# A change to a kernel

A Trainium2 kernel in Tile. Each change is traced through the code before it is run; then its result is given, and at the end why.

## The inputs

From the reference program:

~~~python
D_MODEL = 1024
BATCH = 1
SEQ = 256
DEPTH = 2
N_A_LAYERS = DEPTH // 2
N_B_LAYERS = DEPTH - N_A_LAYERS
DN_HEADS = 8
DN_HEAD_K = 128
DN_HEAD_V = 128
DN_CONV = 4
DN_CHUNK = 64
DN_KEY_WIDTH = DN_HEADS * DN_HEAD_K
DN_VAL_WIDTH = DN_HEADS * DN_HEAD_V
DN_QKV_WIDTH = 2 * DN_KEY_WIDTH + DN_VAL_WIDTH
DN_IN_WIDTH = DN_QKV_WIDTH + DN_VAL_WIDTH + 2 * DN_HEADS
NSA_HEADS = 16
NSA_KV_GROUPS = 4
NSA_HEAD_DIM = 64
NSA_REP = NSA_HEADS // NSA_KV_GROUPS
NSA_WIDTH = NSA_HEADS * NSA_HEAD_DIM
N_BRANCH = 3
CMP_BLOCK = 32
CMP_STRIDE = 16
CMP_HIDDEN = 128
SEL_BLOCK = 64
SEL_TOPK = 16
WINDOW = 512
Q_BLOCK = 128
FORCED_SCORE = 1.0e4
NSA_IN_WIDTH = NSA_WIDTH + N_BRANCH * NSA_WIDTH + N_BRANCH * NSA_HEADS
SHARED_KV_WIDTH = N_BRANCH * 2 * NSA_KV_GROUPS * NSA_HEAD_DIM
ROPE_THETA = 10000.0
NORM_EPS = 1e-6
DEEPNORM_ALPHA = (2.0 * DEPTH) ** 0.25
DEEPNORM_BETA = (8.0 * DEPTH) ** -0.25
kernel_name = 'yoco_gdn_nsa_deepnorm_hybrid'
~~~

The reference program's inputs, by name, type and shape:

~~~text
x: float32 [1, 256, 1024]
a_w_in: float32 [1, 1024, 4112]
a_conv_w: float32 [1, 4, 3072]
a_a_log: float32 [1, 8]
a_dt_bias: float32 [1, 8]
a_norm_w: float32 [1, 128]
a_w_out: float32 [1, 1024, 1024]
a_ln_w: float32 [1, 1024]
a_ln_b: float32 [1, 1024]
s_w_kv: float32 [1024, 1536]
s_pe_k: float32 [32, 64]
s_pe_v: float32 [32, 64]
s_w1_k: float32 [32, 64, 128]
s_w2_k: float32 [128, 64]
s_w1_v: float32 [32, 64, 128]
s_w2_v: float32 [128, 64]
b_w_in: float32 [1, 1024, 4144]
b_w_out: float32 [1, 1024, 1024]
b_ln_w: float32 [1, 1024]
b_ln_b: float32 [1, 1024]
~~~

## The kernel

This version passes the check below. Parts that the changes do not touch are left out, as marked.

~~~python
import math
from contextlib import ExitStack
import numpy as np
import concourse.bass as bass
import concourse.tile as tile
from concourse import mybir
from concourse._compat import with_exitstack
F32 = mybir.dt.float32
F32R = mybir.dt.float32r
BF16 = mybir.dt.bfloat16
AF = mybir.ActivationFunctionType
ALU = mybir.AluOpType
AX = mybir.AxisListType
PSUM = bass.MemoryType.PSUM
P = 128
T = 256
D = 1024
NH = 8
SQRT2 = float((2.0 * 2) ** 0.25)
EPS = 1e-6
UNIT = 129 * 128
NRAW, NSPL, AHEAD, NPOOL, NWARM = 3, 8, 4, 320, 10
UNITS = "001101101101101101011111"
FA = [1] * 26
FB = [1] * 26
NEG = -1e30
C_ID, C_TRI, C_SUF, C_M16, C_BLK, NCON_A = 0, 128, 256, 384, 512, 520
C_CM0, C_CM1, C_ROW, C_BD, C_ROPE, C_KC, NCON_B = 0, 272, 544, 548, 552, 1064, 1192
def make_consts():
    c = np.zeros((P, NCON_A), np.float32)
    p = np.arange(P)[:, None]
    f = np.arange(P)[None, :]
    c[:, C_ID:C_ID + P] = p == f
    c[:, C_TRI:C_TRI + P] = p <= f
    c[:, C_SUF:C_SUF + P] = p > f
    c[:, C_M16:C_M16 + P] = (p // 32 == f // 32) & (p % 32 < 16) & (f % 32 >= 16)
    c[:, C_BLK:C_BLK + 8] = p // 16 == np.arange(8)[None, :]
    ca = c
    c = np.zeros((P, NCON_B), np.float32)
    cm = np.where(f <= p, np.float32(0), np.float32(NEG))
    n = np.arange(16)[None, :]
    for off, t in ((C_CM0, p), (C_CM1, p + P)):
        c[:, off:off + P] = cm
        c[:, off + P:off + 2 * P] = cm
        c[:, off + 256:off + 272] = np.where((n < 15) & (16 * n + 31 <= t), np.float32(0), np.float32(NEG))
    c[:, C_ROW:C_ROW + 1] = p >= 31
    c[:32, C_BD:C_BD + 2] = p[:32] // 16 == np.arange(2)[None, :]
    half = 32
    inv = (10000.0 ** (-np.arange(half, dtype=np.float64) / half)).astype(np.float32)
    def tab(pos):
        ang = pos.astype(np.float32)[:, None] * inv[None, :]
        co, si = np.cos(ang).astype(np.float32), np.sin(ang).astype(np.float32)
        return np.concatenate([co, co], 1), np.concatenate([-si, si], 1)
    for t in range(2):
        co, si = tab(np.arange(P) + t * P)
        s = np.float32(64 ** -0.5)
        for i, a in enumerate((co * s, si * s, co, si)):
            o = C_ROPE + (t * 4 + i) * 64
            c[:, o:o + 64] = a
    co, si = tab(np.minimum(np.arange(16) * 16 + 31, 255))
    for i, a in enumerate((co, si)):
        a = np.concatenate([a.T, a.T], 0)
        c[:, C_KC + i * 64:C_KC + (i + 1) * 64] = np.tile(a, (1, 4))
    return ca, c
@with_exitstack
def trunk(ctx: ExitStack, tc: tile.TileContext, I: dict, out: bass.AP, dbg=None):
    nc = tc.nc
    V, S, G, PE = nc.vector, nc.scalar, nc.gpsimd, nc.tensor
    cp = ctx.enter_context(tc.tile_pool(name="cp", bufs=1))
    ring = ctx.enter_context(tc.tile_pool(name="ring", bufs=4))
    xp_ = ctx.enter_context(tc.tile_pool(name="xp", bufs=1))
    sm = ctx.enter_context(tc.tile_pool(name="sm", bufs=2))
    dr = ctx.enter_context(tc.tile_pool(name="dr", bufs=1, space=bass.MemoryType.DRAM))
    ph = ExitStack()
    pj = ph.enter_context(tc.tile_pool(name="pj", bufs=3, space=PSUM))
    pg = ph.enter_context(tc.tile_pool(name="pg", bufs=5, space=PSUM))
    b8 = ph.enter_context(tc.tile_pool(name="b8", bufs=7))
    b4 = ph.enter_context(tc.tile_pool(name="b4", bufs=3))
    wk = ph.enter_context(tc.tile_pool(name="wk", bufs=3))
    def big(name, shape, dt=F32):
        return b8.tile(shape, dt, tag="b8", name=name)
    def xtile(tag, name, dt=F32R, shape=(P, 8, T)):
        return xp_.tile(list(shape), dt, tag=tag, name=name)
    def bank(name):
        return pg.tile([P, 512], F32, tag="pg", name=name)
    def pjb(name):
        return pj.tile([P, 512], F32, tag="pj", name=name)
    def dump(name, ap):
        if dbg is not None and name in dbg:
            nc.sync.dma_start(dbg[name], ap)
    order = ([("wqkv", i) for i in range(24)] + [("wz", i) for i in range(8)] +
             [("wo", i) for i in range(8)] + [("skv", i) for i in range(4, 12)] +
             [("skv", i) for i in range(0, 4)] + [("bq", i) for i in range(4)] +
             [("w1", i) for i in range(4)] + [("bq", i) for i in range(4, 8)] +
             [("bz", i) for i in range(24)] + [("bo", i) for i in range(8)])
    index = {k: i for i, k in enumerate(order)}
    raws, splits = {}, {}
    state = {"l": 0, "s": 0}
    def load_to(n):
        while state["l"] < min(n, len(order)):
            k = order[state["l"]]
            t = ring.tile([P, 1024], F32, tag="raw", name=f"raw_{k[0]}_{k[1]}", bufs=NRAW)
            nc.sync.dma_start(t, I[k[0]][k[1]])
            raws[k] = t
            state["l"] += 1
    def split_to(n):
        while state["s"] < min(n, len(order)):
# ... lines 108 to 113 left out
            h = ring.tile([P, 1024], F32R, tag="whi", name=f"hi_{k[0]}_{k[1]}", bufs=NSPL)
            l = ring.tile([P, 1024], F32R, tag="wlo", name=f"lo_{k[0]}_{k[1]}", bufs=NSPL)
# ... lines 116 to 118 left out
            splits[k] = (h, l)
    def get(k):
        split_to(index[k] + AHEAD)
        return raws[k] if k[0] == "w1" else splits[k]
    def fm_part(ps, k, half, ah, al_):
        wh, wl = get(k)
        wh = wh.rearrange("p (k f) -> p k f", k=8)
        wl = wl.rearrange("p (k f) -> p k f", k=8)
        for kt in range(4 * half, 4 * half + 4):
            PE.matmul(ps[:, 0:T], wh[:, kt, :], ah[:, kt, :], start=kt == 0, stop=False)
            PE.matmul(ps[:, 0:T], wh[:, kt, :], al_[:, kt, :], start=False, stop=False)
            PE.matmul(ps[:, 0:T], wl[:, kt, :], ah[:, kt, :], start=False, stop=kt == 7)
    def proj_fm(k, ah, al_, name):
        ps = pjb(name)
        for half in range(2):
            fm_part(ps, k, half, ah, al_)
        return ps
    def tm_part(ps, k, part, t, ah, al_):
        wh, wl = get(k)
        wh = wh.rearrange("p (k f) -> p k f", k=2)
        wl = wl.rearrange("p (k f) -> p k f", k=2)
        tt = slice(t * P, (t + 1) * P)
        for k4 in range(2):
            kt = part * 2 + k4
            PE.matmul(ps, ah[:, kt, tt], wh[:, k4, :], start=kt == 0, stop=False)
            PE.matmul(ps, al_[:, kt, tt], wh[:, k4, :], start=False, stop=False)
            PE.matmul(ps, ah[:, kt, tt], wl[:, k4, :], start=False, stop=kt == 7)
    fills = []
    def fill(n):
        for _ in range(n):
            while fills and fills.pop(0)():
                pass
    def add_tm(w, c, ts_, ah, al_, done):
        pst = {}
        def unit(part, t):
            if part == 0:
                pst[t] = pjb(f"p{w}{c}{t}")
            tm_part(pst[t], (w, 4 * c + part), part, t, ah, al_)
            if part == 3:
                done(c, t, pst[t])
        for part in range(4):
            for t in ts_:
                fills.append(lambda part=part, t=t: unit(part, t))
    xT = xtile("x1", "xT", F32)
    wba = cp.tile([P, 8, 16], F32, name="wba")
# ... lines 164 to 167 left out
    al = cp.tile([P, 2, NH], F32, name="al")
    nc.scalar.dma_start(al, I["al"].partition_broadcast(P))
    con = cp.tile([P, NCON_A], F32, name="con")
    nc.gpsimd.dma_start(con, I["ca"])
    cw = cp.tile([P, 24, 4], F32, name="cw")
    nc.gpsimd.dma_start(cw, I["cw"])
    load_to(2)
    nw = cp.tile([P, 1], F32, name="nw")
# ... lines 176 to 178 left out
    ones = cp.tile([P, 1], F32, name="ones")
    V.memset(ones, 1.0)
    mhalf = cp.tile([P, 16], F32, name="mhalf")
    G.memset(mhalf, -0.5)
    phalf = cp.tile([P, 16], F32, name="phalf")
    G.memset(phalf, 0.5)
    xh = xtile("xh", "xh")
    xl = xtile("xl", "xl")
    for q in range(4):
        c = slice(2 * q, 2 * q + 2)
        S.copy(xh[:, c, :], xT[:, c, :])
        V.tensor_tensor(xl[:, c, :], xT[:, c, :], xh[:, c, :].bitcast(F32), op=ALU.subtract)
    gps = bank("gps")
    warm = wk.tile([P, 512], BF16, tag="dg", name="warm", bufs=2)
# ... lines 193 to 199 left out
    ba = wk.tile([16, T], F32, tag="sq", name="ba", bufs=2)
# ... lines 201 to 204 left out
    ea = cp.tile([P, NH], F32, name="ea")
    S.activation(ea, al[:, 0, :], AF.Exp)
    beta = cp.tile([P, 2, NH], F32, name="beta")
# ... lines 208 to 210 left out
    s_ = cp.tile([P, 2, NH], F32, name="s_")
    V.tensor_tensor(s_, lg[:, :, 1, :], al[:, 1:2, :].to_broadcast([P, 2, NH]), op=ALU.add)
    na = cp.tile([P, 2, NH], F32, name="na")
    V.tensor_scalar(na, s_, -1.0, None, op0=ALU.mult)
    V.tensor_tensor(na, na, s_, op=ALU.min)
    e_ = cp.tile([P, 2, NH], F32, name="e_")
    S.activation(e_, na, AF.Exp)
    y_ = cp.tile([P, 2, NH], F32, name="y_")
# ... lines 219 to 221 left out
    y2 = cp.tile([P, 2, NH], F32, name="y2")
    V.tensor_tensor(y2, y_, y_, op=ALU.mult)
    po = cp.tile([P, 2, NH], F32, name="po")
# ... lines 225 to 230 left out
    g = cp.tile([P, 2, NH], F32, name="g")
# ... lines 232 to 236 left out
    gc = cp.tile([P, 24], F32, name="gc")
    def decay():
        PE.matmul(cps[:, 0:16], tri, g.rearrange("p t h -> p (t h)"), start=True, stop=True)
        PE.matmul(cps[:, 16:24], con[:, C_SUF:C_SUF + P], g[:, 0, :], start=True, stop=True)
        V.tensor_copy(gc, cps[:, 0:24])
        for q in range(2):
            hs = slice(4 * q, 4 * q + 4)
            rows = [bank(f"gr{q}{t}") for t in range(2)]
            for t in range(2):
                for h in range(4):
                    u = t * NH + 4 * q + h
                    PE.transpose(rows[t][:, h * P:(h + 1) * P], gc[:, u:u + 1].to_broadcast([P, P]), ident)
            r3 = [r.rearrange("p (h i) -> p h i", h=4) for r in rows]
            def col(o):
                return gc[:, o + 4 * q:o + 4 * q + 4, None].to_broadcast([P, 4, P])
            V.tensor_tensor(E1[:, hs, 0:P], r3[0], col(0), op=ALU.subtract)
            V.tensor_tensor(E1[:, hs, P:T], r3[1], col(16), op=ALU.add)
            V.tensor_tensor(E2[:, hs, :], r3[1], col(8), op=ALU.subtract)
            for e in (E1[:, hs, 0:P], E2[:, hs, :]):
                G.affine_select(e, e, pattern=[[0, 4], [1, P]], base=0, channel_multiplier=-1,
                                compare_op=ALU.is_ge, fill=NEG)
        for q in range(2):
            hs = slice(4 * q, 4 * q + 4)
            S.activation(E1[:, hs, :], E1[:, hs, :], AF.Exp)
            S.activation(E2[:, hs, :], E2[:, hs, :], AF.Exp)
    E1 = big("E1", [P, NH, T])
    E2 = b4.tile([P, NH, P], F32, tag="b4", name="E2")
    def conv_silu(ps, hd, dst=None):
        y = wk.tile([P, T], F32, tag="cv", name=f"cv{hd}", bufs=6)
        xs = wk.tile([P, T], F32, tag="xs", name=f"xs{hd}", bufs=3)
        S.copy(xs, ps[:, 0:T])
        S.activation(y, ps[:, 0:T], AF.Copy, scale=cw[:, hd, 3:4])
        for i in (2, 1, 0):
            s = 3 - i
            V.scalar_tensor_tensor(y[:, s:], xs[:, 0:T - s], cw[:, hd, i:i + 1], y[:, s:],
                                   op0=ALU.mult, op1=ALU.add)
        S.activation(y if dst is None else dst, y, AF.Silu)
        return y
    kf = big("kf", [P, NH, T])
    MT1 = big("MT1", [P, NH, T])
    MT2 = b4.tile([P, NH, P], F32, tag="b4", name="MT2")
    AT1, AT2 = E1, E2
    ssk = cp.tile([P, NH, 2], F32, name="ssk")
    sb = cp.tile([P, NH, 2], F32, name="sb")
    nk = cp.tile([P, NH, 2], F32, name="nk")
    scrM = dr.tile([2 * NH * UNIT], F32, name="scrM")
    scrX = dr.tile([2, P, 256], F32, name="scrX")
    def diag_ap(t):
        return bass.AP(tensor=t.tensor, offset=t.offset, ap=[[16 * 128 + 16, 128], [128, 16], [1, 16]])
    def post_k(h):
        kk = bank(f"kk{h}")
        PE.matmul(kk[:, 0:T], kf[:, h, 0:P], kf[:, h, :], start=True, stop=True)
        PE.matmul(kk[:, T:T + P], kf[:, h, P:T], kf[:, h, P:T], start=True, stop=True)
        for t in range(2):
            dg = wk.tile([P, P], F32, tag="dg", name=f"dg{h}{t}", bufs=2)
            V.tensor_tensor_reduce(out=dg, in0=kk[:, t * T:t * T + P], in1=ident, scale=1.0, scalar=0.0,
                                   op0=ALU.mult, op1=ALU.add, accum_out=ssk[:, h, t:t + 1])
        V.tensor_scalar_add(ssk[:, h, :], ssk[:, h, :], EPS)
        G.tensor_tensor(nk[:, h, :], ssk[:, h, :], phalf[:, 0:2], op=ALU.pow)
        V.reciprocal(sb[:, h, :], ssk[:, h, :])
        V.tensor_tensor(sb[:, h, :], sb[:, h, :], beta[:, :, h], op=ALU.mult)
        V.scalar_tensor_tensor(MT1[:, h, :], kk[:, 0:T], sb[:, h, 0:1], E1[:, h, :], op0=ALU.mult, op1=ALU.mult)
        V.scalar_tensor_tensor(MT2[:, h, :], kk[:, T:T + P], sb[:, h, 1:2], E2[:, h, :],
                               op0=ALU.mult, op1=ALU.mult)
        if h % 4 == 3:
            for t in range(2):
                src = MT1[:, h - 3:h + 1, 0:P] if t == 0 else MT2[:, h - 3:h + 1, :]
                d = bass.AP(tensor=scrM.tensor, offset=scrM.offset + (t * NH + h - 3) * UNIT,
                            ap=[[128, 128], [UNIT, 4], [1, 128]])
                nc.gpsimd.dma_start(d, src)
    Vt = big("Vt", [P, 2, NH, P])
    vfs = {}
    def post_v(h):
        vt = bank(f"vt{h}")
        for t in range(2):
            PE.transpose(vt[:, t * P:(t + 1) * P], vfs[h][:, t * P:(t + 1) * P], ident)
        for t in range(2):
            S.activation(Vt[:, t, h, :], vt[:, t * P:(t + 1) * P], AF.Copy, scale=nk[:, h, t:t + 1])
    for h in range(NH):
        ps = proj_fm(("wqkv", 2 * h), xh, xl, f"pv{h}")
        if h == 0:
            decay()
        else:
            post_k(h - 1)
        vfs[h] = conv_silu(ps, 2 * NH + h)
        ps = proj_fm(("wqkv", 2 * h + 1), xh, xl, f"pk{h}")
        if h:
            post_v(h - 1)
        conv_silu(ps, h, kf[:, h, :])
    ya = wk.tile([P, 2, 16, 16], F32, tag="Y", name="ya", bufs=4)
    yb = wk.tile([P, 2, 16, 16], F32, tag="Y", name="yb", bufs=4)
    Bd, Xs, XsT, fs_ = ya[:, 0], ya[:, 1], yb[:, 0], yb[:, 1]
    G.memset(Xs, 0.0)
    for r in range(16):
        G.memset(Xs[:, r, r:r + 1], 1.0)
    Xc = wk.tile([P, 2, 16, 16], F32, tag="Y", name="Xc", bufs=4)
    X = [None, None]
    blk = con[:, C_BLK:C_BLK + 8]
    m16 = con[:, C_M16:C_M16 + P][:, None, :].to_broadcast([P, NH, P])
    Ms, Ys = [None, None], {}
    lo, hi = slice(0, 64), slice(64, 128)
    def inv_substitute():
        nc.gpsimd.dma_start(Bd, diag_ap(scrM))
        for r in range(15):
            n = 15 - r
            tm = fs_
            V.tensor_tensor(tm[:, 0:n, 0:r + 1], Bd[:, r, r + 1:16].unsqueeze(2).to_broadcast([P, n, r + 1]),
                            Xs[:, r:r + 1, 0:r + 1].to_broadcast([P, n, r + 1]), op=ALU.mult)
            V.tensor_tensor(Xs[:, r + 1:16, 0:r + 1], Xs[:, r + 1:16, 0:r + 1], tm[:, 0:n, 0:r + 1],
                            op=ALU.subtract)
        V.tensor_copy(XsT, Xs.rearrange("p a b -> p b a"))
        nc.gpsimd.dma_start(scrX[0], Xs.rearrange("p a b -> p (a b)"))
        nc.gpsimd.dma_start(scrX[1], XsT.rearrange("p a b -> p (a b)"))
        for m in range(2):
            nc.gpsimd.dma_start(Xc[:, m], bass.AP(tensor=scrX.tensor, offset=scrX.offset + m * P * 256,
                                                  ap=[[16, 128], [2048, 16], [1, 16]]))
    def inv_expand(t):
        X[t] = big(f"X{t}", [P, 2, NH, P])
        for m in range(2):
            xo = X[t][:, m].rearrange("p u (b i) -> p u b i", b=8)
            V.tensor_tensor(xo, Xc[:, m, t * 8:(t + 1) * 8, None, :].to_broadcast([P, 8, 8, 16]),
                            blk[:, None, :, None].to_broadcast([P, 8, 8, 16]), op=ALU.mult)
        Ms[t] = b4.tile([P, NH, P], F32, tag="b4", name=f"Ms{t}")
        G.tensor_tensor(Ms[t], MT1[:, :, 0:P] if t == 0 else MT2, m16, op=ALU.mult)
    def inv_y16(t, q):
        yp = bank(f"yp{t}{q}")
        for h in range(4):
            PE.matmul(yp[:, h * P:(h + 1) * P], Ms[t][:, 4 * q + h, :], X[t][:, 0, 4 * q + h, :],
                      start=True, stop=True)
        Ys[t, q] = wk.tile([P, 4, P], F32, tag="Y", name=f"Y{t}{q}", bufs=4)
        S.copy(Ys[t, q].rearrange("p a b -> p (a b)"), yp)
    def inv_x16(t, q):
        Y = Ys[t, q]
        x1p = bank(f"x1p{t}{q}")
        x2p = bank(f"x2p{t}{q}")
        for h in range(4):
            PE.matmul(x1p[:, h * P:(h + 1) * P], X[t][:, 1, 4 * q + h, :], Y[:, h, :], start=True, stop=True)
            PE.matmul(x2p[:, h * P:(h + 1) * P], Y[:, h, :], X[t][:, 1, 4 * q + h, :], start=True, stop=True)
        for m, pp in ((0, x1p), (1, x2p)):
            xx = X[t][:, m, 4 * q:4 * q + 4, :].rearrange("p a b -> p (a b)")
            V.tensor_tensor(xx, xx, pp, op=ALU.subtract)
    def inv_y32(t):
        yp = bank(f"y32{t}")
        for h in range(NH):
            for b in range(2):
                l_, h_ = slice(64 * b, 64 * b + 32), slice(64 * b + 32, 64 * b + 64)
                M_ = MT1[l_, h, h_] if t == 0 else MT2[l_, h, h_]
                PE.matmul(yp[h_, h * 32:(h + 1) * 32], M_, X[t][l_, 0, h, l_], start=True, stop=True)
        Ys[t, 2] = wk.tile([P, NH, 32], F32, tag="Y", name=f"Y32{t}", bufs=4)
        for b in range(2):
            h_ = slice(64 * b + 32, 64 * b + 64)
            S.copy(Ys[t, 2][h_].rearrange("p a b -> p (a b)"), yp[h_, 0:256])
    def inv_x32(t):
        Y = Ys[t, 2]
        xp = bank(f"x32{t}")
        for h in range(NH):
            for b in range(2):
                l_, h_ = slice(64 * b, 64 * b + 32), slice(64 * b + 32, 64 * b + 64)
                PE.matmul(xp[h_, h * 32:(h + 1) * 32], X[t][h_, 1, h, h_], Y[h_, h, :], start=True, stop=True)
                PE.matmul(xp[l_, h * 32:(h + 1) * 32], Y[h_, h, :], X[t][h_, 1, h, h_], start=True, stop=True)
        for b in range(2):
            l_, h_ = slice(64 * b, 64 * b + 32), slice(64 * b + 32, 64 * b + 64)
            S.mul(X[t][h_, 0, :, l_], xp[h_, 0:256].rearrange("p (a b) -> p a b", a=8), -1.0)
            V.tensor_scalar(X[t][l_, 1, :, h_], xp[l_, 0:256].rearrange("p (a b) -> p a b", a=8), -1.0, None,
                            op0=ALU.mult)
    def inv_y64(t):
        yp = bank(f"y64{t}")
        for h in range(NH):
            M_ = MT1[lo, h, hi] if t == 0 else MT2[lo, h, hi]
            PE.matmul(yp[hi, h * 64:(h + 1) * 64], M_, X[t][lo, 0, h, lo], start=True, stop=True)
        Ys[t, 3] = wk.tile([P, NH, 64], F32, tag="Y", name=f"Y64{t}", bufs=4)
        S.copy(Ys[t, 3][hi].rearrange("p a b -> p (a b)"), yp[hi, :])
    def inv_x64(t):
        xp = bank(f"x64{t}")
        for h in range(NH):
            PE.matmul(xp[lo, h * 64:(h + 1) * 64], Ys[t, 3][hi, h, :], X[t][hi, 1, h, hi], start=True, stop=True)
        V.tensor_scalar(X[t][lo, 1, :, hi], xp[lo, :].rearrange("p (a b) -> p a b", a=8), -1.0, None, op0=ALU.mult)
    sqp = cps
    qfs = {}
    def post_q(h):
        qf = qfs[h]
        sq = wk.tile([P, T], F32, tag="sq", name=f"sq{h}", bufs=2)
        S.activation(sq, qf, AF.Square)
        qk = bank(f"qk{h}")
        PE.matmul(qk[:, 0:T], kf[:, h, 0:P], qf, start=True, stop=True)
        PE.matmul(qk[:, T:T + P], kf[:, h, P:T], qf[:, P:T], start=True, stop=True)
        for t in range(2):
            PE.matmul(sqp[:, 32 + t * 8 + h:33 + t * 8 + h], sq[:, t * P:(t + 1) * P], ones, start=True, stop=True)
        V.scalar_tensor_tensor(AT1[:, h, :], qk[:, 0:T], sb[:, h, 0:1], E1[:, h, :], op0=ALU.mult, op1=ALU.mult)
        V.scalar_tensor_tensor(AT2[:, h, :], qk[:, T:T + P], sb[:, h, 1:2], E2[:, h, :],
                               op0=ALU.mult, op1=ALU.mult)
    steps = {2: [lambda: inv_expand(0)], 3: [lambda: inv_expand(1), lambda: inv_y16(0, 0)],
             4: [lambda: inv_y16(0, 1), lambda: inv_x16(0, 0), lambda: inv_y16(1, 0)],
             5: [lambda: inv_x16(0, 1), lambda: inv_y16(1, 1), lambda: inv_x16(1, 0)],
             6: [lambda: inv_y32(0), lambda: inv_x16(1, 1), lambda: inv_x32(0)],
             7: [lambda: inv_y32(1), lambda: inv_y64(0), lambda: inv_x32(1)]}
    for h in range(NH):
        ps = proj_fm(("wqkv", 16 + h), xh, xl, f"pq{h}")
        if h == 0:
            post_k(NH - 1)
            inv_substitute()
        else:
            post_q(h - 1)
        if h == 1:
            post_v(NH - 1)
        qfs[h] = conv_silu(ps, NH + h)
        for f in steps.get(h, ()):
            f()
    dump("MT1", MT1)
    zs = xtile("x1", "zs", F32, (P, 2, D))
    def z_done(c, t, ps):
        S.activation(zs[:, t, c * 512:(c + 1) * 512], ps, AF.Silu)
    for c in range(2):
        add_tm("wz", c, (0, 1), xh, xl, z_done)
    lnp = {}
    def load_ln(nm, t):
        lnp[nm] = t
        nc.gpsimd.dma_start(t, I[nm].partition_broadcast(P))
    Z1 = Vt
    ops = {}
    def s_z1(q):
        zp = bank(f"z1p{q}")
        for h in range(4):
            PE.matmul(zp[:, h * P:(h + 1) * P], X[0][:, 1, 4 * q + h, :], Vt[:, 0, 4 * q + h, :],
                      start=True, stop=True)
        S.copy(Z1[:, 0, 4 * q:4 * q + 4, :].rearrange("p a b -> p (a b)"), zp)
    def s_lp(q):
        lp = bank(f"lp{q}")
        for h in range(4):
            PE.matmul(lp[:, h * P:(h + 1) * P], MT1[:, 4 * q + h, P:T], Z1[:, 0, 4 * q + h, :], start=True, stop=True)
        v2 = Vt[:, 1, 4 * q:4 * q + 4, :].rearrange("p a b -> p (a b)")
        V.tensor_tensor(v2, v2, lp, op=ALU.subtract)
    def s_z2(q):
        zp = bank(f"z2p{q}")
        for h in range(4):
            PE.matmul(zp[:, h * P:(h + 1) * P], X[1][:, 1, 4 * q + h, :], Vt[:, 1, 4 * q + h, :],
                      start=True, stop=True)
        S.copy(Z1[:, 1, 4 * q:4 * q + 4, :].rearrange("p a b -> p (a b)"), zp)
    def s_o1(q):
        op = ops[0, q] = bank(f"o1{q}")
        for h in range(4):
            PE.matmul(op[:, h * P:(h + 1) * P], AT1[:, 4 * q + h, 0:P], Z1[:, 0, 4 * q + h, :], start=True, stop=True)
    def s_o2(q):
        op = ops[1, q] = bank(f"o2{q}")
        for h in range(4):
            c = slice(h * P, (h + 1) * P)
            PE.matmul(op[:, c], AT1[:, 4 * q + h, P:T], Z1[:, 0, 4 * q + h, :], start=True, stop=False)
            PE.matmul(op[:, c], AT2[:, 4 * q + h, :], Z1[:, 1, 4 * q + h, :], start=False, stop=True)
    rr, ogs = {}, {}
    epsq = cp.tile([P, 2, NH], F32, name="epsq")
    def rms(t, q):
        sq = wk.tile([P, 4, P], F32, tag="Y", name=f"osq{t}{q}", bufs=4)
        S.activation(sq.rearrange("p a b -> p (a b)"), ops[t, q], AF.Square)
        ms = sm.tile([P, 4], F32, tag="ms", name=f"ms{t}{q}")
        V.tensor_reduce(ms, sq, axis=AX.X, op=ALU.add)
        V.scalar_tensor_tensor(ms, ms, 1.0 / 128, epsq[:, t, 4 * q:4 * q + 4], op0=ALU.mult, op1=ALU.add)
        rr[t, q] = sm.tile([P, 4], F32, tag="r", name=f"r{t}{q}", bufs=4)
        G.tensor_tensor(rr[t, q], ms, mhalf[:, 0:4], op=ALU.pow)
    def gate(t, q):
        og = ogs[t, q] = wk.tile([P, 4, P], F32, tag="Y", name=f"og{t}{q}", bufs=4)
        for h in range(4):
            c = (4 * q + h) * P
            V.scalar_tensor_tensor(og[:, h, :], ops[t, q][:, h * P:(h + 1) * P], rr[t, q][:, h:h + 1],
                                   zs[:, t, c:c + P], op0=ALU.mult, op1=ALU.mult)
    def out_t(t, q):
        tp = bank(f"otp{t}{q}")
        for h in range(4):
            PE.transpose(tp[:, h * P:(h + 1) * P], ogs[t, q][:, h, :], ident)
        oh = oTh[:, 4 * q:4 * q + 4, t * P:(t + 1) * P]
        tp3 = tp.rearrange("p (a b) -> p a b", a=4)
        S.activation(oh, tp3, AF.Copy, scale=nw)
        V.scalar_tensor_tensor(oTl[:, 4 * q:4 * q + 4, t * P:(t + 1) * P], tp3, nw, oh.bitcast(F32),
                               op0=ALU.mult, op1=ALU.subtract)
    fill(1)
    post_q(NH - 1)
    V.tensor_scalar(epsq, sqp[:, 32:48].rearrange("p (t h) -> p t h", t=2), EPS, EPS * 128,
                    op0=ALU.add, op1=ALU.mult)
    inv_x64(0)
    inv_y64(1)
    fill(1)
    s_z1(0)
    s_z1(1)
    inv_x64(1)
    fill(1)
    s_lp(0)
    s_lp(1)
    s_o1(0)
    fill(2)
    s_z2(0)
    s_z2(1)
    rms(0, 0)
    fill(2)
    s_o2(0)
    rms(1, 0)
    fill(2)
    gate(0, 0)
    gate(1, 0)
    s_o1(1)
    rms(0, 1)
    fill(2)
    oTh = big("oTh", [P, 8, T], F32R)
    oTl = big("oTl", [P, 8, T], F32R)
    out_t(0, 0)
    s_o2(1)
    rms(1, 1)
    fill(2)
    out_t(1, 0)
    fill(4)
    xt_ = big("xtok", [P, 2, D])
    nc.scalar.dma_start(xt_, I["xtok"])
    lna = big("lna", [P, 2, D])
    load_ln("alw", lna[:, 0, :])
    load_ln("alb", lna[:, 1, :])
    gate(0, 1)
    gate(1, 1)
    dump("Z", Z1)
    def residual_ln(pst, xin, t, w, b, dst):
        st = sm.tile([P, 2, 6], F32, tag="st", name=f"st_{w}{t}")
        for c in range(2):
            cc = slice(c * 512, (c + 1) * 512)
            V.scalar_tensor_tensor(dst[:, cc], xin[:, cc], SQRT2, pst[c], op0=ALU.mult, op1=ALU.add)
            V.bn_stats(st[:, c, :], dst[:, cc])
        mv = sm.tile([P, 2], F32, tag="mv", name=f"mv_{w}{t}")
        V.bn_aggr(mv, st.rearrange("p a b -> p (a b)"))
        V.tensor_scalar_add(mv[:, 1:2], mv[:, 1:2], EPS)
        G.tensor_tensor(mv[:, 1:2], mv[:, 1:2], mhalf[:, 0:1], op=ALU.pow)
        for c in range(2):
            cc = slice(c * 512, (c + 1) * 512)
            V.scalar_tensor_tensor(dst[:, cc], dst[:, cc], mv[:, 0:1], lnp[w][:, cc], op0=ALU.subtract, op1=ALU.mult)
            V.scalar_tensor_tensor(dst[:, cc], dst[:, cc], mv[:, 1:2], lnp[b][:, cc], op0=ALU.mult, op1=ALU.add)
    def transpose_split(src, t, q, dh, dl, nb):
        tp = nb(f"tp_{dh.name}{t}{q}")
        for h in range(4):
            PE.transpose(tp[:, h * P:(h + 1) * P], src(4 * q + h), ident)
        tp3 = tp[:, 0:512].rearrange("p (a b) -> p a b", a=4)
        oh = dh[:, 4 * q:4 * q + 4, t * P:(t + 1) * P]
        S.copy(oh, tp3)
        V.tensor_tensor(dl[:, 4 * q:4 * q + 4, t * P:(t + 1) * P], tp3, oh.bitcast(F32), op=ALU.subtract)
    x1 = xtile("x1", "x1", F32, (P, 2, D))
    x1h = xtile("xh", "x1h")
    x1l = xtile("xl", "x1l")
    po_ = {}
    def o_done(c, t, ps):
        po_[t, c] = ps
        if c == 1:
            residual_ln([po_[t, 0], po_[t, 1]], xt_[:, t, :], t, "alw", "alb", x1[:, t, :])
# ... lines 583 to 590 left out
    for q in range(2):
        transpose_split(lambda k: x1[:, 0, k * P:(k + 1) * P], 0, q, x1h, x1l, bank)
    dump("x1", x1)
    ph.close()
    ph = ctx.enter_context(ExitStack())
    pj = ph.enter_context(tc.tile_pool(name="pjb", bufs=2, space=PSUM))
    ps_ = ph.enter_context(tc.tile_pool(name="ps", bufs=2, space=PSUM))
    pt_ = ph.enter_context(tc.tile_pool(name="pt", bufs=1, space=PSUM))
    b8 = ph.enter_context(tc.tile_pool(name="b8b", bufs=2))
    wk = ph.enter_context(tc.tile_pool(name="wkb", bufs=2))
    cb = wk.tile([P, NCON_B], F32, name="cb", bufs=1)
    nc.gpsimd.dma_start(cb, I["cb"])
    w2 = wk.tile([P, 320], F32, name="w2", bufs=1)
    nc.gpsimd.dma_start(w2, I["w2"])
    wg = wk.tile([P, 8, P], F32, tag="zz0", name="wg", bufs=1)
    G.memset(wg[:, :, 48:P], 0.0)
    nc.gpsimd.dma_start(wg[:, :, 0:48], I["bg"])
    def sbank(name):
        return ps_.tile([P, 2, 512], F32, tag="s", name=name)
    def tbank(name):
        return pt_.tile([P, 512], F32, tag="t", name=name)
    def obank(name):
        return pt_.tile([P, 512], F32, tag="o", name=name)
    def rope(src, n, t, which, name):
# ... lines 615 to 617 left out
        A = wk.tile([P, n, 64], F32, tag="ra", name=f"ra{name}", bufs=6)
        B = wk.tile([P, n, 64], F32, tag="ra", name=f"rb{name}", bufs=6)
# ... lines 620 to 624 left out
        for q in range(n // 4):
            HL = wk.tile([P, 4, 2, 64], F32R, tag="hl", name=f"hl{name}{q}", bufs=3)
# ... lines 627 to 631 left out
    kh = wk.tile([P, 4, 528], F32R, name="kh", bufs=1)
    kl = wk.tile([P, 4, 528], F32R, name="kl", bufs=1)
    vt_ = wk.tile([P, 2, 2, 4, 65], F32, name="vtok", bufs=1)
# ... lines 635 to 638 left out
    def kv_done(c, t, ps):
        kind = c - 1
        S.copy(vt_[:, kind, t, :, 0:64], ps[:, 256:512].rearrange("p (a d) -> p a d", d=64))
        HL, = rope(ps[:, 0:256], 4, t, 2, f"k{kind}{t}")
        kq.append((kind, t, HL))
    def k_post():
        kind, t, HL = kq.pop(0)
        tp = tbank(f"ktp{kind}{t}")
        for g_ in range(4):
            PE.transpose(tp[:, g_ * P:(g_ + 1) * P], HL[:, g_, :], ident)
        tp3 = tp.rearrange("p (a b) -> p a b", a=4)
        c0 = t * 272 + kind * P
        c = slice(c0, c0 + P)
        S.copy(kh[0:64, :, c], tp3[0:64])
        V.tensor_copy(kh[64:128, :, c], tp3[0:64])
        S.copy(kl[0:64, :, c], tp3[64:128])
        V.tensor_copy(kl[64:128, :, c], tp3[64:128])
# ... lines 656 to 659 left out
    for q in range(2):
        transpose_split(lambda k: x1[:, 1, k * P:(k + 1) * P], 1, q, x1h, x1l, tbank if q else obank)
    k_post()
    fill(4)
# ... lines 664 to 667 left out
    C2 = wk.tile([P, 2, 8, 5, 16], F32, tag="zz3", name="C2", bufs=1)
    G.memset(C2[:, :, :, 4, :], 0.0)
    for a, nm in enumerate(("pek", "pev")):
        pe_ = sm.tile([P, 16], F32, tag="pe", name=nm)
# ... lines 672 to 674 left out
    for a in range(2):
        for gp in range(2):
            ps = proj_fm(("skv", 2 * a + gp), x1h, x1l, f"pc{a}{gp}")
            pv = ps[:, 0:T].rearrange("p (n m c) -> p m n c", n=16, m=8, c=2)
            for g2 in range(2):
                src = pv[64 * g2:64 * g2 + 64]
                S.copy(C2[0:64, a, :, 2 * gp + g2, :], src[:, :, :, 0])
                V.tensor_copy(C2[64:128, a, :, 2 * gp + g2, :], src[:, :, :, 1])
            if kq:
                k_post()
    hid = wk.tile([P, 2, 4, 16], F32, name="hid", bufs=1)
    G.memset(hid, 0.0)
    vbd = wk.tile([32, 4, 2, 65], F32, name="vbd", bufs=1)
    bd = cb[0:32, C_BD:C_BD + 2]
    def compress(a):
        w1 = [get(("w1", 2 * a + n0)).rearrange("p (m h) -> p m h", m=8) for n0 in range(2)]
        hp = tbank(f"hp{a}") if a else obank(f"hp{a}")
        for m in range(16):
            n0 = m // 8
            PE.matmul(hp[:, 0:75], w1[n0][:, m % 8, :], C2[:, a, m % 8, :, n0:n0 + 15], start=m == 0, stop=m == 15)
        hb = sm.tile([P, 1], F32, tag="hb", name=f"hb{a}")
        V.tensor_copy(hb, hp[:, 60:61])
        S.activation(hid[:, a, :, 0:15], hp[:, 0:60].rearrange("p (g n) -> p g n", g=4), AF.Silu, bias=hb)
    def compressed_k():
# ... lines 699 to 702 left out
        kc = sm.tile([P, 64], F32, tag="kc", name="kc")
        kc2 = sm.tile([P, 64], F32, tag="kc2", name="kc2")
# ... lines 705 to 710 left out
    def compressed_v():
        vcp = tbank("vcp")
        for g_ in range(4):
            hr = sm.tile([P, 2, 16], F32, tag="hr", name=f"hr{g_}")
            G.tensor_copy(hr, hid[:, 1, g_:g_ + 1, :].to_broadcast([P, 2, 16]))
            PE.matmul(vcp[0:32, g_ * 64:(g_ + 1) * 64], hr.rearrange("p a b -> p (a b)"), w2[:, 256:320],
                      start=True, stop=True)
        for g_ in range(4):
            V.tensor_tensor(vbd[:, g_, :, 0:64], vcp[0:32, None, g_ * 64:(g_ + 1) * 64].to_broadcast([32, 2, 64]),
                            bd[:, :, None].to_broadcast([32, 2, 64]), op=ALU.mult)
        G.tensor_copy(vbd[:, :, :, 64], bd[:, None, :].to_broadcast([32, 4, 2]))
    qT = [b8.tile([P, 8, T], F32R, tag="b8", name=f"qT{i}") for i in range(2)]
    qq = []
    def q_done(c, t, ps):
        for q, HL in enumerate(rope(ps, 8, t, 0, f"q{c}{t}")):
            qq.append((c, t, q, HL))
    def q_post():
        c, t, q, HL = qq.pop(0)
        tp = tbank(f"qtp{c}{t}{q}")
        for h in range(4):
            PE.transpose(tp[:, h * P:(h + 1) * P], HL[:, h, :], ident)
        S.copy(qT[c][:, 4 * q:4 * q + 4, t * P:(t + 1) * P], tp.rearrange("p (a b) -> p a b", a=4))
    zz = {}
    def bz_done(c, t, ps):
        i = 2 * t + c // 3
        if i not in zz:
            zz[i] = wk.tile([P, 1536], F32, tag=f"zz{i}", name=f"zz{i}", bufs=1)
        zdone.add((c, t))
        th = wk.tile([P, 512], F32, tag="ra", name=f"th{c}{t}", bufs=6)
        S.activation(th, ps, AF.Tanh, scale=0.5)
        V.scalar_tensor_tensor(zz[i][:, (c % 3) * 512:(c % 3 + 1) * 512], th, 1.0, ps, op0=ALU.add, op1=ALU.mult)
    def zview(t, c0, n):
        i, o = c0 // 1536, c0 % 1536
        return zz[2 * t + i][:, o:o + n]
# ... lines 745 to 768 left out
    def need_z(t, cols):
        while not all((c, t) in zdone for c in range(-(-cols // 512))):
            fill(1)
# ... lines 772 to 774 left out
    wgh = wk.tile([P, 8, P], F32R, tag="zz2", name="wgh", bufs=1)
    wgl = wk.tile([P, 8, P], F32R, tag="zz1", name="wgl", bufs=1)
    S.copy(wgh, wg)
    V.tensor_tensor(wgl, wg, wgh.bitcast(F32), op=ALU.subtract)
    gt = cp.tile([P, 2, 48], F32, name="gt")
# ... lines 780 to 784 left out
    gf = sm.tile([48, T], F32, tag="gf", name="gf", bufs=1)
# ... lines 786 to 797 left out
    order1 = [(1, h) for h in range(16)]
    units = [order0.pop(0) if k == "0" else order1.pop(0) for k in UNITS]
    S_, PT_, PTT, PC, PCT = {}, {}, {}, {}, {}
    cnt = {"n": 0}
    def scores(u):
        t, h = u
        sp = S_[u] = sbank(f"s{t}{h}")
        for j in range(2):
            hh = h + j if t == 0 else h
            lq = qT[hh // 8][:, hh % 8, t * P:(t + 1) * P]
            n = 272 if t == 0 or j == 0 else 256
            c0 = 272 if t == 1 and j == 1 else 0
            for i, kk in enumerate((kh, kl)):
                PE.matmul(sp[:, j, 0:n], lq, kk[:, hh // 4, c0:c0 + n], start=i == 0, stop=i == 1)
    def softmax(u):
        t, h = u
        sp = S_[u]
        cm = cb[:, C_CM0:C_CM0 + 272] if t == 0 else cb[:, C_CM1:C_CM1 + 272]
        if t == 0:
            V.tensor_tensor(sp[:, :, 0:272], sp[:, :, 0:272], cm[:, None, :].to_broadcast([P, 2, 272]), op=ALU.add)
        else:
            V.tensor_tensor(sp[:, 1, 0:256], sp[:, 1, 0:256], cm[:, 0:256], op=ALU.add)
            V.tensor_tensor(sp[:, 0, 256:272], sp[:, 0, 256:272], cm[:, 256:272], op=ALU.add)
        mx = sm.tile([P, 6], F32, tag="mx", name=f"mx{t}{h}", bufs=4)
        pt = PT_[u] = wk.tile([P, 2, 2, P], F32, tag="hl", name=f"pt{t}{h}", bufs=3)
        if t == 0 or h % 2 == 0:
            PC[t, h] = wk.tile([P, 2, 16], F32, tag="Pc", name=f"Pc{t}{h}", bufs=4)
        Pc = PC[t, h - h % 2]
        s4 = sp[:, :, 0:256].rearrange("p j (b k) -> p j b k", b=2)
        if t == 0:
            V.tensor_reduce(mx[:, 0:4].rearrange("p (j b) -> p j b", j=2), s4, axis=AX.X, op=ALU.max, negate=True)
            V.tensor_reduce(mx[:, 4:6], sp[:, :, 256:272], axis=AX.X, op=ALU.max, negate=True)
            for j in range(2):
                for b in range(2):
                    S.activation(pt[:, j, b, :], s4[:, j, b, :], AF.Exp, bias=mx[:, 2 * j + b:2 * j + b + 1])
                S.activation(Pc[:, j, :], sp[:, j, 256:272], AF.Exp, bias=mx[:, 4 + j:5 + j])
        else:
            V.tensor_reduce(mx[:, 0:2], s4.rearrange("p j b k -> p b j k"), axis=AX.XY, op=ALU.max, negate=True)
            V.tensor_reduce(mx[:, 4:5], sp[:, 0, 256:272], axis=AX.X, op=ALU.max, negate=True)
# ... lines 837 to 839 left out
    def transposes(u):
# ... lines 841 to 846 left out
        PT = PTT[u] = wk.tile([P, 2, 2, P], F32, tag="ra", name=f"PT{t}{h}", bufs=6)
        (S.copy if cnt["n"] % 2 else V.tensor_copy)(PT.rearrange("p a b c -> p (a b c)"), tp)
        cnt["n"] += 1
        if t == 0 or h % 2:
# ... lines 851 to 853 left out
            PCT[t, h] = wk.tile([32, P], F32, tag="PcT", name=f"PcT{t}{h}", bufs=2)
            S.copy(PCT[t, h], c)
    def readout(t, h):
# ... lines 857 to 860 left out
        for r in range(2):
            PT = PTT[0, h] if t == 0 else PTT[1, h + r]
            for b in range(2):
                if t == 0:
                    PE.matmul(o3[:, r, 1 + b, :], PT[:, r, b, :], vt_[:, b, 0, g_, :], start=True, stop=True)
                else:
                    for j in range(2):
                        PE.matmul(o3[:, r, 1 + b, :], PT[:, j, b, :], vt_[:, b, j, g_, :], start=j == 0, stop=j == 1)
        PE.matmul(o3[:, :, 0, :], PCT[t, h], vbd[:, g_, :, :], start=True, stop=True)
        rc = sm.tile([P, 2, 3], F32, tag="rc", name=f"rc{t}{h}")
        V.reciprocal(rc, o3[:, :, :, 64])
        V.tensor_tensor(rc, rc, gt[:, t, h * 3:h * 3 + 6].rearrange("p (r b) -> p r b", b=3), op=ALU.mult)
        W = wk.tile([P, 2, 3, 64], F32, tag="W", name=f"W{t}{h}", bufs=2)
# ... lines 874 to 882 left out
    def merge(t, k0, n, nb):
        tp = nb(f"tp_b{t}{k0}")
        for k in range(n):
            PE.transpose(tp[:, k * P:(k + 1) * P], zview(t, (k0 + k) * 384, 128), ident)
        tp3 = tp[:, 0:n * P].rearrange("p (a b) -> p a b", a=n)
        oh = bT[0][:, k0:k0 + n, t * P:(t + 1) * P]
        S.copy(oh, tp3)
        V.tensor_tensor(bT[1][:, k0:k0 + n, t * P:(t + 1) * P], tp3, oh.bitcast(F32), op=ALU.subtract)
        return True
    def bo_unit(t, c, part):
        if part == 0:
            pb_[t, c] = pjb(f"pbo{c}{t}")
        tm_part(pb_[t, c], ("bo", 4 * c + part), part, t, *bT)
        if part == 3 and c == 1:
            residual_ln([pb_[t, 0], pb_[t, 1]], x1[:, t, :], t, "blw", "blb", x1[:, t, :])
            nc.sync.dma_start(out[t * P:(t + 1) * P, :], x1[:, t, :])
    def add_bo(t, pairs):
        for c, part in pairs:
            fills.append(lambda c=c, part=part: bo_unit(t, c, part))
    ready = []
    def advance():
        if cnt["t0"] == 8:
            cnt["t0"] = 0
            cnt["bo"] = 1
            while fills:
                fill(1)
            bT.extend((xtile("xh", "bTh"), xtile("xl", "bTl")))
            split_to(len(order))
            for nm in ("blw", "blb"):
                load_ln(nm, ring.tile([P, D], F32, tag="raw", name=nm, bufs=NRAW))
            fills.append(lambda: merge(0, 0, 4, tbank))
            fills.append(lambda: merge(0, 4, 4, obank))
            add_bo(0, [(c, part) for c in range(2) for part in range(4)])
        while cnt["bo"] and ready:
            g_ = ready.pop(0)
            fills.insert(min(1, len(fills)), lambda g_=g_: merge(1, 2 * g_, 2, obank))
            add_bo(1, [(0, g_), (1, g_)])
    cnt.update(t0=0, bo=0)
    n = len(units)
    for i in range(n + 2):
        fill(FA[i])
        if i < n:
            scores(units[i])
        fill(FB[i])
        if 1 <= i <= n:
            transposes(units[i - 1])
        if i < n:
            softmax(units[i])
        if i >= 2:
            t, h = units[i - 2]
            if t == 0 or h % 2:
                readout(t, h - h % 2)
                if t == 0:
                    cnt["t0"] += 1
                elif h % 4 == 3:
                    ready.append(h // 4)
                advance()
    while fills:
        fill(1)
def _fm(w, cols, n):
    a = w[:, cols].reshape(8, P, n, P)
    return np.ascontiguousarray(a.transpose(2, 1, 0, 3)).reshape(n, P, 1024)
def _tm(w, cols, n):
    a = w[:, cols].reshape(4, 2, P, n, 512)
    return np.ascontiguousarray(a.transpose(3, 0, 2, 1, 4)).reshape(4 * n, P, 1024)
def layout(inp):
    A = {k: np.asarray(v) for k, v in inp.items()}
    x = A["x"][0]
    w = A["a_w_in"][0]
    r = np.arange
    o = {}
    o["xT"] = x.T.reshape(8, P, T).transpose(1, 0, 2)
    o["xtok"] = x.reshape(2, P, D).transpose(1, 0, 2)
    vk = [r(b + P * h, b + P * h + P) for h in range(NH) for b in (2048, 1024)]
    o["wqkv"] = _fm(w, np.concatenate(vk + [r(1024)]), 24)
    o["wz"] = _tm(w, r(3072, 4096), 2)
    o["wba"] = w[:, 4096:4112].reshape(8, P, 16).transpose(1, 0, 2)
    cw = A["a_conv_w"][0].reshape(4, 24, P)
    cw = cw[:, np.concatenate([r(8, 16), r(0, 8), r(16, 24)])]
    o["cw"] = cw.transpose(2, 1, 0)
    o["al"] = np.stack([A["a_a_log"][0], A["a_dt_bias"][0]])
    o["nw"] = A["a_norm_w"][0].reshape(P, 1)
    o["wo"] = _tm(A["a_w_out"][0], r(1024), 2)
    o["alw"], o["alb"] = A["a_ln_w"][0], A["a_ln_b"][0]
    o["blw"], o["blb"] = A["b_ln_w"][0], A["b_ln_b"][0]
    kv = A["s_w_kv"]
    o["skv"] = np.concatenate([_fm(kv, r(512), 4), _tm(kv, r(512, 1536), 2)])
    o["w1"] = np.concatenate([A[k].reshape(2, 8, 2, 64, 128).transpose(0, 2, 3, 1, 4).reshape(2, P, 1024)
                              for k in ("s_w1_k", "s_w1_v")])
    for k in ("k", "v"):
        o["pe" + k] = A["s_pe_" + k].reshape(16, 2, 64).transpose(1, 2, 0).reshape(P, 16)
    w2 = A["s_w2_k"]
    sw = np.concatenate([w2[:, 32:], w2[:, :32]], 1)
    o["w2"] = np.concatenate([w2, w2, sw, sw, A["s_w2_v"]], 1)
    b = A["b_w_in"][0]
    o["bq"] = _tm(b, r(1024), 2)
    zc = 1024 + r(3072).reshape(3, 16, 64).transpose(1, 0, 2).reshape(-1)
    o["bz"] = _tm(b, zc, 6)
    gcols = 4096 + r(48).reshape(3, 16).T.reshape(-1)
    o["bg"] = b[:, gcols].reshape(8, P, 48).transpose(1, 0, 2)
    o["bo"] = _tm(A["b_w_out"][0], r(1024), 2)
    o["ca"], o["cb"] = make_consts()
    return {k: np.ascontiguousarray(v) for k, v in o.items()}
def kernel(**inputs):
    import concourse.bacc as _bacc
    import concourse.tile as _tile
    from concourse.bass_utils import run_bass_kernel_spmd as _run
    nc = _bacc.Bacc("TRN2", target_bir_lowering=False, num_devices=1)
    arrays, aps = {}, {}
    for name, a in layout(inputs).items():
        arrays[f"in_{name}"] = a
        aps[name] = nc.dram_tensor(f"in_{name}", a.shape, mybir.dt.from_np(a.dtype), kind="ExternalInput").ap()
    out = nc.dram_tensor("out_0", (T, D), F32, kind="ExternalOutput").ap()
    with _tile.TileContext(nc, schedule_with_timeline_sim=True) as tc:
        trunk(tc, aps, out)
    r = _run(nc, [arrays], core_ids=[0])
    return np.asarray(r.results[0]["out_0"]).reshape(1, T, D)
~~~

## The check

Each version is built for the chip and then run in the instruction-level simulator with its race detector on. The run must end, and the outputs must be finite and agree with the reference within bounds. A version can fail by a data race, a semaphore race, a deadlock, NaN or inf, wrong values, a read of memory that it has not written, or a refusal by the build. The simulator fills memory that was never written with NaN and refuses most reads of bytes that still belong to an earlier tile. Tile gives a tile its slot at its first write; tiles of one tag take their slots in the order in which the code first writes them, while other ready work may be reordered; a deadlock over slots is found when the kernel is built.

## Change 1, to the kernel above

~~~diff
--- before.py
+++ after.py
@@ -20,6 +20,16 @@
 EPS = 1e-6
 UNIT = 129 * 128
 NRAW, NSPL, AHEAD, NPOOL, NWARM = 3, 8, 4, 320, 10
+LAG, VLAG = 2, 6
+HEADS = ([("v", 0), ("v", 1)] + [("k", h) for h in range(8)] + [("v", h) for h in range(2, 8)] +
+         [("q", h) for h in range(8)])
+STEPS = {11: ["inv_load()"], 13: ["inv_rows(0, 4)"], 14: ["inv_rows(4, 8)"], 15: ["inv_rows(8, 12)"],
+         16: ["inv_rows(12, 15)", "inv_store()"], 18: ["inv_expand(0)"],
+         19: ["inv_expand(1)", "inv_y16(0, 0)"],
+         20: ["inv_y16(0, 1)", "inv_x16(0, 0)", "inv_y16(1, 0)"],
+         21: ["inv_x16(0, 1)", "inv_y16(1, 1)", "inv_x16(1, 0)"],
+         22: ["inv_y32(0)", "inv_x16(1, 1)", "inv_x32(0)"],
+         23: ["inv_y32(1)", "inv_y64(0)", "inv_x32(1)"]}
 UNITS = "001101101101101101011111"
 FA = [1] * 26
 FB = [1] * 26
@@ -312,17 +322,6 @@
             PE.transpose(vt[:, t * P:(t + 1) * P], vfs[h][:, t * P:(t + 1) * P], ident)
         for t in range(2):
             S.activation(Vt[:, t, h, :], vt[:, t * P:(t + 1) * P], AF.Copy, scale=nk[:, h, t:t + 1])
-    for h in range(NH):
-        ps = proj_fm(("wqkv", 2 * h), xh, xl, f"pv{h}")
-        if h == 0:
-            decay()
-        else:
-            post_k(h - 1)
-        vfs[h] = conv_silu(ps, 2 * NH + h)
-        ps = proj_fm(("wqkv", 2 * h + 1), xh, xl, f"pk{h}")
-        if h:
-            post_v(h - 1)
-        conv_silu(ps, h, kf[:, h, :])
     ya = wk.tile([P, 2, 16, 16], F32, tag="Y", name="ya", bufs=4)
     yb = wk.tile([P, 2, 16, 16], F32, tag="Y", name="yb", bufs=4)
     Bd, Xs, XsT, fs_ = ya[:, 0], ya[:, 1], yb[:, 0], yb[:, 1]
@@ -335,15 +334,17 @@
     m16 = con[:, C_M16:C_M16 + P][:, None, :].to_broadcast([P, NH, P])
     Ms, Ys = [None, None], {}
     lo, hi = slice(0, 64), slice(64, 128)
-    def inv_substitute():
+    def inv_load():
         nc.gpsimd.dma_start(Bd, diag_ap(scrM))
-        for r in range(15):
+    def inv_rows(r0, r1):
+        for r in range(r0, r1):
             n = 15 - r
             tm = fs_
             V.tensor_tensor(tm[:, 0:n, 0:r + 1], Bd[:, r, r + 1:16].unsqueeze(2).to_broadcast([P, n, r + 1]),
                             Xs[:, r:r + 1, 0:r + 1].to_broadcast([P, n, r + 1]), op=ALU.mult)
             V.tensor_tensor(Xs[:, r + 1:16, 0:r + 1], Xs[:, r + 1:16, 0:r + 1], tm[:, 0:n, 0:r + 1],
                             op=ALU.subtract)
+    def inv_store():
         V.tensor_copy(XsT, Xs.rearrange("p a b -> p b a"))
         nc.gpsimd.dma_start(scrX[0], Xs.rearrange("p a b -> p (a b)"))
         nc.gpsimd.dma_start(scrX[1], XsT.rearrange("p a b -> p (a b)"))
@@ -430,18 +431,20 @@
              5: [lambda: inv_x16(0, 1), lambda: inv_y16(1, 1), lambda: inv_x16(1, 0)],
              6: [lambda: inv_y32(0), lambda: inv_x16(1, 1), lambda: inv_x32(0)],
              7: [lambda: inv_y32(1), lambda: inv_y64(0), lambda: inv_x32(1)]}
-    for h in range(NH):
-        ps = proj_fm(("wqkv", 16 + h), xh, xl, f"pq{h}")
-        if h == 0:
-            post_k(NH - 1)
-            inv_substitute()
-        else:
-            post_q(h - 1)
-        if h == 1:
-            post_v(NH - 1)
-        qfs[h] = conv_silu(ps, NH + h)
-        for f in steps.get(h, ()):
-            f()
+    post = {"v": post_v, "k": post_k, "q": post_q}
+    convs = {"v": lambda h, ps: vfs.__setitem__(h, conv_silu(ps, 2 * NH + h)),
+             "k": lambda h, ps: conv_silu(ps, h, kf[:, h, :]),
+             "q": lambda h, ps: qfs.__setitem__(h, conv_silu(ps, NH + h))}
+    for i, (m, h) in enumerate(HEADS):
+        ps = proj_fm(("wqkv", i), xh, xl, f"p{m}{h}")
+        if i == 1:
+            decay()
+        for j in range(i + 1):
+            if j + (VLAG if j < 2 else LAG) == i:
+                post[HEADS[j][0]](HEADS[j][1])
+        convs[m](h, ps)
+        for f in STEPS.get(i, ()):
+            eval(f)
     dump("MT1", MT1)
     zs = xtile("x1", "zs", F32, (P, 2, D))
     def z_done(c, t, ps):
@@ -507,6 +510,7 @@
         S.activation(oh, tp3, AF.Copy, scale=nw)
         V.scalar_tensor_tensor(oTl[:, 4 * q:4 * q + 4, t * P:(t + 1) * P], tp3, nw, oh.bitcast(F32),
                                op0=ALU.mult, op1=ALU.subtract)
+    post_q(NH - 2)
     fill(1)
     post_q(NH - 1)
     V.tensor_scalar(epsq, sqp[:, 32:48].rearrange("p (t h) -> p t h", t=2), EPS, EPS * 128,
@@ -953,8 +957,8 @@
     o = {}
     o["xT"] = x.T.reshape(8, P, T).transpose(1, 0, 2)
     o["xtok"] = x.reshape(2, P, D).transpose(1, 0, 2)
-    vk = [r(b + P * h, b + P * h + P) for h in range(NH) for b in (2048, 1024)]
-    o["wqkv"] = _fm(w, np.concatenate(vk + [r(1024)]), 24)
+    first = {"q": 0, "k": 1024, "v": 2048}
+    o["wqkv"] = _fm(w, np.concatenate([r(first[m] + P * h, first[m] + P * h + P) for m, h in HEADS]), 24)
     o["wz"] = _tm(w, r(3072, 4096), 2)
     o["wba"] = w[:, 4096:4112].reshape(8, P, 16).transpose(1, 0, 2)
     cw = A["a_conv_w"][0].reshape(4, 24, P)
~~~

### Trace

1. Hunks in order.
 - Constants: adds `LAG, VLAG`, `HEADS` (24 entries) and `STEPS` (strings for `eval`).
 - Removal of the v/k loop: `decay`, `post_k(0..6)`, `post_v(0..6)` and the k and v convolutions lose their calls there. The `G.memset` calls on `Xs` (tag "Y") are now issued before any projection.
 - `inv_substitute` becomes `inv_load`, `inv_rows(r0, r1)` and `inv_store`. It touches `ya`, `yb`, `Xc`, `scrM` and `scrX`.
 - Removal of the q loop: one 24-trip loop replaces it, using tags "pj", "pg", "cv", "xs", "b8", "b4" and "Y", with delayed posts.
 - `post_q(NH - 2)` is added before `fill(1)`.
 - `layout`: the columns of `wqkv` follow `HEADS`.

2. HEADS by hand: i=0 v0, 1 v1, 2..9 k0..k7, 10..15 v2..v7, 16..23 q0..q7. That is 2+8+6+8 = 24. The layout takes `first[m] + P*h` with q 0, k 1024, v 2048, so block i holds the columns of head `HEADS[i]`. The old order used 2048 and 1024 for v and k and 0..1023 for q, the same bases. `_fm(w, ..., 24)` receives 24*128 = 3072 columns. `cw` is stacked as k, q, v, and `convs` calls `conv_silu` with h, NH+h and 2*NH+h for them. Weights and filters match.

3. Weight ring: `proj_fm(("wqkv", i), ...)` for i=0..23 walks `order` in sequence. The old code walked 2h, 2h+1, then 16+h, which is also 0..23. `split_to(index[k] + AHEAD)` therefore makes the same raw/whi/wlo sequence. The inside of `split_to` is partly left out, but its call sequence has not changed.

4. Which post runs when?
 - j=0 fires at 6, j=1 at 7, and every j≥2 at j+2.
 - i=4 post_k(0), i=5 post_k(1), i=6 post_v(0) then post_k(2), i=7 post_v(1) then post_k(3).
 - i=11 post_k(7), i=12 post_v(2), i=17 post_v(7), i=18 post_q(0), i=23 post_q(5).
 - j=22 and j=23 would need i=24 and 25, so they are absent from the loop. `post_q(NH - 2)` and `post_q(NH - 1)` after it supply them.
 Every head is posted exactly once.

5. Reads before writes? post_v(0) reads `nk[:, 0, :]`, written by post_k(0) at i=4, before i=6. post_v(1) reads `nk[:, 1, :]`, written at i=5. post_v(2) at 12 reads what post_k(2) wrote at 6. post_k(0) reads `kf[:, 0, :]`, written by the convolution at i=2, and `E1`/`E2`, written by `decay()` at i=1. post_q(0) at 18 reads `sb` and `kf[:, 0, :]`, complete by 11. `vfs[0]` is set at i=0 and `qfs[6]` at i=22. No read lacks its writer.

6. `AT1, AT2 = E1, E2`: post_q overwrites E1 in place for head h. The last post_k reading E1 is at i=11 and the first post_q is at 18, so the values are still the decay factors when post_k uses them.

7. "cv" slots (6): v0 must survive until post_v(0). Tiles of trips 0..5 fill six slots. The seventh tile is first written by the convolution at i=6, which the code places after that trip's posts, so v0's last reader already stands ahead of it. Trip 7 needs one slot: v1 was read by post_v(1) just before, and the k tiles free theirs once Silu writes `kf`. In the middle, trip 13: v2 was posted at 12, v3 is live until 13, leaving few live tiles. At the end, q6 and q7 are live and nothing more of the tag is asked for. Could post_v(0) itself wait on a later slot? It needs nk from post_k(0), a "pg" bank and, for `Vt`, the fourth of the seven "b8" slots. No cycle.

8. PSUM: a "pj" tile of trip i is written by the projection and read by the convolution after the posts, with three buffers. The posts use "pg", not "pj". In "pg", `cps` stays live until `epsq`, or shares a held bank (its definition is left out). The others are short: kk is read by the dg reductions and MT writes, vt by two activations, qk by AT writes. `decay` takes two row banks per q, drained before the next pair needs more than five. Nothing holds a bank across trips except as before.
 The `sqp` columns 32..47 are single matmuls with start and stop, so clearing has_written bits of the bank costs no sum. Columns 0..23 were consumed by `V.tensor_copy(gc, ...)` long before.

9. The substitution: inv_load at i=11 comes after post_k(7) in that trip, because posts precede `STEPS`. scrM is written at post_k(3) (i=7) and post_k(7) (i=11), each for t=0 and 1. The DRAM read therefore follows both writes in code, and Tile derives the wait from tile accesses. The Trainium skill's DMA page says that two DMAs on one queue are not ordered and only the full completion count is; that wait belongs to the tracked dependence on the `scrM` tile, the same edge as in the unsplit form. inv_rows covers 0..3, 4..7, 8..11 and 12..14, all 15 rows in order. `fs_` and `XsT` are separate halves of `yb`. inv_store at 16 writes scrX and Xc, ahead of inv_expand(0) at 18.

10. `Xs` memsets moved early: who else takes tag "Y" before? Nobody: order is ya, yb (first row), Xc (inv_store), then Y00 at i=19. Y01 at 20 is the fifth and takes a slot released by ya or yb, whose last readers are in inv_store. Y10 is sixth and Y11 at 21 seventh; Xc's readers, inv_expand(0) and inv_expand(1), precede both. The later tiles keep the old sequence.

11. "b4" (3 slots): E2, MT2, Ms0, then Ms1 at i=19. Ms1 must have Ms0's slot, released by inv_y16(0, 1) at i=20, later in code. Is that a deadlock? inv_y16(0, 1) needs Ms0, X0, a "pg" bank and a Y slot. The pg tiles ahead of it are vt7, qk0..qk2 and yp00, none of which reads Ms1. Its Y slot is ya's or yb's. The first consumer of Ms1, inv_y16(1, 0), is after it. The wait is finite: Ms1 is a Pool write and its blocker is a PE group with ready inputs. Pool work after it in code that post_q or conv_silu needs: none printed. `split_to` may put work on Pool, but which engine is not shown, and ready work may pass.

12. "b8" (7 slots): first writes are E1 (1), kf (2), MT1 (4), Vt (6), X0 (18), X1 (19), oTh; then oTl, which needs a released slot, such as kf's after post_q(7). post_q(6) and post_q(7) both stand before out_t. It closes.

13. `eval(f)`: it is called directly in trunk's for body, so its locals are trunk's. `inv_load`, `inv_rows` and `inv_store` are plain locals, and `inv_expand` and the others are cells that are bound by then. All ten keys 11, 13..16 and 18..23 name defined functions; `inv_y64(0)` and `inv_x32(1)` at 23 match the old key 7. The rest is old key plus 16. The reused names `m`, `h`, `i` are not captured by any printed closure: the inner functions bind their own. The old `steps` is built and unused.

14. The tail: `post_q(NH - 2)` and `post_q(NH - 1)` both precede the `epsq` read of sqp 32..47, so all 16 columns are written. inv_x64(0) follows inv_y64(0) at 23, and inv_y64(1) follows inv_x32(1). MT1 and X operands and start partitions are unchanged, so no new operand form appears. The SBUF footprint does not grow.

15. Weighing: no fault was found. The riskiest new access is post_v(0) reading `vfs[0]` six trips after its write from a six-slot tag, closed by the k tiles, which free their slots once Silu writes `kf`. Second is Ms1's wait on Ms0, whose order matches the earlier one. The version is expected to pass, with small doubt over slots and unseen Pool work.

Verdict before the run: it passes the check (chance of passing: 92 in 100).

### Result

The version passed the check.

## Why change 1 passed

A near version read memory that it had not written, or went out of bounds:

~~~text
RuntimeError: Attempt to read data for sbuf tensor nk_202 (id: 44) accessed memory that's uninitialized
~~~

From that version to this one:

~~~diff
--- before.py
+++ after.py
@@ -21,5 +21,5 @@
 UNIT = 129 * 128
 NRAW, NSPL, AHEAD, NPOOL, NWARM = 3, 8, 4, 320, 10
-LAG = 2
+LAG, VLAG = 2, 6
 HEADS = ([("v", 0), ("v", 1)] + [("k", h) for h in range(8)] + [("v", h) for h in range(2, 8)] +
          [("q", h) for h in range(8)])
@@ -440,6 +440,7 @@
         if i == 1:
             decay()
-        if i >= LAG:
-            post[HEADS[i - LAG][0]](HEADS[i - LAG][1])
+        for j in range(i + 1):
+            if j + (VLAG if j < 2 else LAG) == i:
+                post[HEADS[j][0]](HEADS[j][1])
         convs[m](h, ps)
         for f in STEPS.get(i, ()):
~~~

The weakest point is `post_v`, which scales by `scale=nk[:, h, t:t + 1]`. Only `post_k(h)` writes that slice, through `G.tensor_tensor(nk[:, h, :], ...)`.

`HEADS` puts v0 and v1 at trips 0 and 1, but k0 and k1 at trips 2 and 3. In the near version every post came two trips later, so `post_v(0)` stood at trip 2 and `post_k(0)` at trip 4. The first read of `nk` had no earlier writer, and the message names `nk_202` as uninitialized. Tile can order a read only after a write that the code has already issued.

Here `j + (VLAG if j < 2 else LAG) == i` moves the two v posts to trips 6 and 7, after `post_k(0)` at 4 and `post_k(1)` at 5. The other v heads are posted from trip 12 on, after all `post_k` calls, the last of which is at 11.

The delay may also have an upper edge. Tag "cv" has six slots, and trips 0 to 5 write its first six tiles. The seventh tile is first written by `convs[m](h, ps)` in trip 6, after `post_v(0)`, the last reader of v0, in the same trip. The deciding rule, a write before the read in issue order, comes from the code and the message. A longer `VLAG` was not run.

On a chip. No chip run of this version is shown, and a pass in the simulator leaves that open.

The trace in hindsight. The forecast was right. Step 5 decided it, placing the `nk` writes at trips 4 and 5 before the reads at 6 and 7. Step 7 checked the six slots of tag "cv" for the same delay. Step 13 is false in "All ten keys 11, 13..16 and 18..23": there are eleven. Step 3 leaned on the left-out `split_to`, step 8 on the left-out definition of `cps`, and step 11 on unseen Pool work. The pass settles the doubt about a slot deadlock from Ms1 waiting on Ms0, and that the `eval` names resolve.

To carry over. When posts are delayed by a fixed number of trips over a reordered list, compute for each early item the trip of its post and the trip that writes each operand it reads. Then check the longer delay against the slot count of the tile it keeps alive.
